# A change to a kernel

A Trainium2 kernel in raw Bass. Each change is traced through the code before it is run; then its result is given, and at the end why.

## The inputs

From the reference program:

~~~python
D_MODEL = 2048
BATCH = 1
SEQ = 256
DEPTH = 1
CHUNK = 64
Q_BLOCK = 128
PLE_DIM = 256
FOX_HEADS = 8
FOX_HEAD_DIM = D_MODEL // 16
GLA_HEADS = 4
GLA_KEY_DIM = D_MODEL // 16
GLA_VAL_DIM = D_MODEL // 8
GLA_GATE_RANK = 16
GLA_GATE_TAU = 16.0
D_FF = ((8 * D_MODEL // 3 + 255) // 256) * 256
EPS = 1e-6
FOX_W = FOX_HEADS * FOX_HEAD_DIM
GLA_KW = GLA_HEADS * GLA_KEY_DIM
GLA_VW = GLA_HEADS * GLA_VAL_DIM
IN_SPLITS = (FOX_W, FOX_W, FOX_W, FOX_HEADS, GLA_KW, GLA_KW, GLA_VW, GLA_VW, GLA_GATE_RANK)
D_IN = sum(IN_SPLITS)
kernel_name = "hybrid_fox_gla_macaron_ple"
_drawn_inputs = setup_inputs
def setup_inputs(seed: int = 0) -> dict:
    key = jax.random.key(seed)
    ks = iter(jax.random.split(key, 32))
    f32 = jnp.float32
    def w(shape, fan_in):
        return jax.random.normal(next(ks), (DEPTH,) + shape, f32) * (fan_in ** -0.5)
    def gain(shape):
        return 1.0 + 0.05 * jax.random.normal(next(ks), shape, f32)
    def bias(shape, mean=0.0, std=0.01):
        return mean + std * jax.random.normal(next(ks), shape, f32)
    return {
        "x": jax.random.normal(next(ks), (BATCH, SEQ, D_MODEL), f32),
        "p": jax.random.normal(next(ks), (DEPTH, BATCH, SEQ, PLE_DIM), f32),
        "ffn1_norm": gain((DEPTH, D_MODEL)),
        "ffn1_w_gate": w((D_MODEL, D_FF), D_MODEL),
        "ffn1_w_up": w((D_MODEL, D_FF), D_MODEL),
        "ffn1_w_down": w((D_FF, D_MODEL), D_FF),
        "mix_norm": gain((DEPTH, D_MODEL)),
        "w_in": w((D_MODEL, D_IN), D_MODEL),
        "fox_forget_bias": bias((DEPTH, FOX_HEADS), mean=3.0, std=0.1),
        "gla_gate_up": w((GLA_GATE_RANK, GLA_KW), GLA_GATE_RANK),
        "gla_gate_bias": bias((DEPTH, GLA_KW)),
        "gla_head_norm": gain((DEPTH, GLA_VAL_DIM)),
        "w_branch_fox": w((FOX_W, D_MODEL), FOX_W),
        "w_branch_gla": w((GLA_VW, D_MODEL), GLA_VW),
        "w_merge_gate": w((D_MODEL, 2 * D_MODEL), D_MODEL),
        "b_merge_gate": bias((DEPTH, 2 * D_MODEL)),
        "w_out": w((D_MODEL, D_MODEL), D_MODEL),
        "ffn2_norm": gain((DEPTH, D_MODEL)),
        "ffn2_w_gate": w((D_MODEL, D_FF), D_MODEL),
        "ffn2_w_up": w((D_MODEL, D_FF), D_MODEL),
        "ffn2_w_down": w((D_FF, D_MODEL), D_FF),
        "ple_norm": gain((DEPTH, D_MODEL)),
        "w_ple_proj": w((PLE_DIM, D_MODEL), PLE_DIM),
        "w_ple_gate": w((D_MODEL, D_MODEL), D_MODEL),
        "final_norm": gain((D_MODEL,)),
    }
def setup_inputs(seed=0):
    import zlib
    import numpy as np
    out = dict(_drawn_inputs(seed))
    spreads = {}
    factors = {'fox_forget_bias': 43.144,
     'gla_gate_bias': 8.0,
     'gla_head_norm': 4.05,
     'b_merge_gate': 8.0,
     'ffn2_norm': 3.282,
     'ple_norm': 143.998}
    for name, (base, spread) in spreads.items():
        noise = np.random.default_rng([zlib.crc32(name.encode()), seed]).standard_normal(out[name].shape)
        drawn = base * np.exp(spread * noise) if base else spread * noise
        out[name] = __import__('jax').numpy.asarray(drawn.astype(out[name].dtype))
    for name, factor in factors.items():
        out[name] = (out[name] * factor).astype(out[name].dtype)
    return out
~~~

## The kernel

This version passes the check below. Parts that the changes do not touch are left out, as marked.

~~~python
from contextlib import ExitStack
import concourse.bass as bass
from concourse import mybir
P = 128
F32 = mybir.dt.float32
F32R = mybir.dt.float32r
ALU = mybir.AluOpType
ACT = mybir.ActivationFunctionType
AX_X = mybir.AxisListType.X
TOK = 256
TT = TOK // P
D = 2048
KD = D // P
# ... lines 14 to 19 left out
DK = 128
# ... lines 21 to 24 left out
EPS = 1e-6
COLS = 512
BK = 2
RING = 4
NEG = -3.0e38
FQ, FK, FV, GQ, GK, GV, GR = 0, 8, 16, 24, 28, 32, 40
# ... lines 31 to 42 left out
PLE_GROUPS = (("E", 0, 0, "acc0"), ("E", 1, 1, "fox"), ("G", 0, 2, "acc2"), ("E", 2, 10, "fox"),
# ... lines 44 to 57 left out
def build(nc, x, p, ffn1_norm, ffn1_w_gate, ffn1_w_up, ffn1_w_down, mix_norm, w_in,
# ... lines 59 to 61 left out
    BLOCK, GROUP, TURN, END = starts()
    x_tm = x[0].rearrange("(t p) d -> p t d", p=P)
    out_tm = out[0].rearrange("(t p) d -> p t d", p=P)
    with ExitStack() as ctx:
        def sb(name, shape, dt=F32):
            return ctx.enter_context(nc.sbuf_tensor(name, shape, dt))
        def shared(*views):
            size, made = 0, []
            for name, shape, dt in views:
                with nc.sbuf_tensor(name, shape, dt) as made_one:
                    made.append(made_one)
# ... lines 73 to 76 left out
            sb(views[0][0] + "_room", [P, size // 4])
            return made
        def sem(name):
            return ctx.enter_context(nc.semaphore(name))
        h = sb("h", [P, TT, D])
        x_hi, x_lo = sb("x_hi", [P, KD, TOK], F32R), sb("x_lo", [P, KD, TOK], F32R)
        slab_r, slab = shared(("slab_r", [P, SLABS, TOK], F32R), ("slab", [P, SLABS, TT, P], F32))
        gates, y_r = shared(("gates", [P, 8, TT, COLS], F32), ("y_r", [P, 2 * KD, TOK], F32R))
        raw = sb("raw", [P, RING, BK, COLS])
        w_hi, w_lo = sb("w_hi", [P, RING, BK, COLS], F32R), sb("w_lo", [P, RING, BK, COLS], F32R)
        scratch = sb("scratch", [P, TT, COLS])
        ident = sb("ident", [P, P])
        later_in_chunk = sb("later_in_chunk", [P, P])
        up_to = sb("up_to", [P, P])
        ones = sb("ones", [P, P])
        behind = sb("behind", [P, TT, TOK])
        causal = sb("causal", [P, 3 * P])
        in_chunk = sb("in_chunk", [P, 2])
        gains_rows = sb("gains_rows", [4 * KD + 2, P])
        gains = sb("gains", [P, 4 * KD + 2])
# ... lines 97 to 102 stand in the diff
        thin_rows = sb("thin_rows", [P, TOK])
        thin_z = sb("thin_z", [P, TT, 2 * THIN_FOX])
        thin_e = sb("thin_e", [P, TT, HEADS])
        log_f = sb("log_f", [P, TT, HEADS])
        qk_t = sb("qk_t", [P, 2 * TOK])
        masked_log_f = sb("masked_log_f", [P, 2, 3, P])
        probs = sb("probs", [P, 3 * P])
        probs_t = sb("probs_t", [P, 3 * P])
        neg_max, row_sum, row_inv = sb("neg_max", [P, 2]), sb("row_sum", [P, 2]), sb("row_inv", [P, 2])
        gq_t = sb("gq_t", [P, 2, TOK])
        state = sb("state", [P, 2, DV])
        decay = sb("decay", [P, GH * 4])
        gla_sumsq, gla_meansq, gla_rstd = sb("gla_sumsq", [P, 2]), sb("gla_meansq", [P, 2]), sb("gla_rstd", [P, 2])
        log_a = gates[:, 7, :, :]
        thin_flat = gates[:, 6, :, :].rearrange("p t c -> p (t c)")
        thin_raw = thin_flat[:, 0:KD * THIN].rearrange("p (k c) -> p k c", k=KD)
# ... lines 119 to 121 left out
        embedding = gates[:, 0:4, :, :]
        final_gain = gates[:, 4:6, :, :].rearrange("p g t c -> p (g t c)")
        p_tm = gates[:, 6, 0, :].rearrange("p (t c) -> p t c", t=TT)
        P_HI, P_LO = 2 * KD - 4, 2 * KD - 2
        acc = [ctx.enter_context(nc.psum_tensor(f"acc{i}", [P, COLS], F32)) for i in range(4)]
        turn_bank = [ctx.enter_context(nc.psum_tensor(f"turn{i}", [P, COLS], F32)) for i in range(2)]
        fox_bank = [ctx.enter_context(nc.psum_tensor(f"fox{i}", [P, COLS], F32)) for i in range(2)]
        raw_full = [sem(f"raw_full{i}") for i in range(RING)]
        hi_split = sem("hi_split")
        lo_split = sem("lo_split")
        multiplied = sem("multiplied")
        read_out = sem("read_out")
        turned = sem("turned")
        turned_hi = sem("turned_hi")
        turned_lo = sem("turned_lo")
        x_full = [sem(f"x_full{i}") for i in range(KD // BK)]
        first_gains_full, gains_full = sem("first_gains_full"), sem("gains_full")
        gains_turned, gains_ready = sem("gains_turned"), sem("gains_ready")
        ident_ready, consts = sem("ident_ready"), sem("consts")
        pool_chain = sem("pool_chain")
        silu_done = sem("silu_done")
        sumsq_done = sem("sumsq_done")
        meansq_done, rstd_done = sem("meansq_done"), sem("rstd_done")
        sigmoid_done = sem("sigmoid_done")
        dve_chain = sem("dve_chain")
        act_chain = sem("act_chain")
        thin_full, thin_zeroed, thin_hi_done, thin_lo_done = (sem(n) for n in ("thin_full", "thin_zeroed", "thin_hi_done", "thin_lo_done"))
        thin_copied, thin_turned = sem("thin_copied"), sem("thin_turned")
        thin_mult, thin_scaled, thin_neg, thin_log = (sem(n) for n in ("thin_mult", "thin_scaled", "thin_neg", "thin_log"))
        log_f_done, down_turned, down_ready = sem("log_f_done"), sem("down_turned"), sem("down_ready")
        decay_mult, decay_log, log_a_done = sem("decay_mult"), sem("decay_log"), sem("log_a_done")
        suffix_mult, suffix_exp, k_decayed = sem("suffix_mult"), sem("suffix_exp"), sem("k_decayed")
        bias_full = [sem("bias_full0"), sem("bias_full1")]
        fox_turned, fox_qk, fox_masked, fox_scored = (sem(n) for n in ("fox_turned", "fox_qk", "fox_masked", "fox_scored"))
        fox_max, fox_exp, fox_probs, fox_probs_turned = (sem(n) for n in ("fox_max", "fox_exp", "fox_probs", "fox_probs_turned"))
        fox_probs_t, fox_mixed, fox_y_hi, fox_y_lo = (sem(n) for n in ("fox_probs_t", "fox_mixed", "fox_y_hi", "fox_y_lo"))
        gla_q_turned, gla_q_ready, gla_kv, gla_state = (sem(n) for n in ("gla_q_turned", "gla_q_ready", "gla_kv", "gla_state"))
        gla_read, gla_squares, gla_means, gla_rstds = (sem(n) for n in ("gla_read", "gla_squares", "gla_means", "gla_rstds"))
        gla_y, gla_y_turned, gla_y_hi, gla_y_lo = (sem(n) for n in ("gla_y", "gla_y_turned", "gla_y_hi", "gla_y_lo"))
        tail_full = sem("tail_full")
        embedded = sem("embedded")
# ... lines 163 to 170 stand in the diff
        block = ctx.enter_context(nc.Block())
        @block.sync
        def _(sp):
            def slot_free(blk):
                sp.wait_ge(lo_split, blk - RING + 1)
            def load(blk, src):
                if blk >= RING:
                    slot_free(blk)
                sp.dma_start(raw[:, blk % RING, :, :], src.rearrange("(k p) c -> p k c", p=P))\
                  .then_inc(raw_full[blk % RING], 32)
            def load_pair(slot, j, w_gate, w_up, col):
                half = COLS // 2
                for w, at in ((w_gate, 0), (w_up, half)):
                    sp.dma_start(raw[:, slot, :, at:at + half],
                                 w[0, BK * P * j:BK * P * (j + 1), bass.ds(col, half)]
                                 .rearrange("(k p) c -> p k c", p=P)).then_inc(raw_full[slot], 16)
            def feed_forward(up, down, w_gate, w_up, w_down, kt0, kts):
                b, n = BLOCK[up], PHASES[up][0]
                first = 1 if b == 0 else 0
                if first:
                    for j in range(8):
                        piece = slice(BK * P * j, BK * P * (j + 1))
                        sp.dma_start(h[:, :, piece], x_tm[:, :, piece]).then_inc(x_full[j], 16)
                        if j >= RING:
                            slot_free(j)
                        load_pair(j % RING, j, w_gate, w_up, 0)
                with sp.Fori(first, n) as i:
                    for j in range(8):
                        slot_free(b + 8 * i + j)
                        load_pair(j % RING, j, w_gate, w_up, kt0 * P + i * (COLS // 2))
                b = BLOCK[down]
                for c in range(4):
                    for j in range(kts // BK):
                        r = (kt0 + BK * j) * P
                        load(b + c * (kts // BK) + j, w_down[0, r:r + BK * P, COLS * c:COLS * (c + 1)])
            def plain(blk, w, row, col):
                load(blk, w[0, row:row + BK * P, col:col + COLS])
            feed_forward("up1a", "down1a", ffn1_w_gate, ffn1_w_up, ffn1_w_down, 0, HALF_KT[0])
            feed_forward("up1b", "down1b", ffn1_w_gate, ffn1_w_up, ffn1_w_down, HALF_KT[0], HALF_KT[1])
            for g in range(12):
                col = COLS * g + (HEADS if g >= 6 else 0)
                for j in range(8):
                    plain(BLOCK["project"] + 8 * g + j, w_in, BK * P * j, col)
            for g in range(8):
                for j in range(8):
                    plain(BLOCK["merge"] + 8 * g + j, w_merge_gate, BK * P * j, COLS * g)
            for c in range(4):
                for n, w in enumerate((w_branch_fox, w_branch_gla)):
                    for j in range(4):
                        plain(BLOCK["branch"] + 8 * c + 4 * n + j, w, BK * P * j, COLS * c)
            for g in range(4):
                for j in range(8):
                    plain(BLOCK["out"] + 8 * g + j, w_out, BK * P * j, COLS * g)
            feed_forward("up2a", "down2a", ffn2_w_gate, ffn2_w_up, ffn2_w_down, 0, HALF_KT[0])
            feed_forward("up2b", "down2b", ffn2_w_gate, ffn2_w_up, ffn2_w_down, HALF_KT[0], HALF_KT[1])
            for kind, c, first, _ in PLE_GROUPS:
                if kind == "E":
                    plain(BLOCK["ple"] + first, w_ple_proj, 0, COLS * c)
                else:
# ... lines 230 to 241 stand in the diff
                nc.gpsimd.affine_select(out=ap, in_=ap, pattern=pattern, compare_op=op, fill=fill,
                                        base=base, channel_multiplier=channel).then_inc(pool_chain, 1)
            nc.gpsimd.memset(ident[:], 0.0).then_inc(pool_chain, 1)
            pool.wait_ge(pool_chain, 1)
            select(ident[:], [[-1, P]], 0, 1, 1.0, ALU.not_equal)
            pool.wait_ge(pool_chain, 2)
            nc.gpsimd.memset(meansq[:], 1.0).then_inc(ident_ready, 1)
            pool.dma_start(gains_rows[KD:2 * KD, :], mix_norm[0].rearrange("(k p) -> k p", p=P)).then_inc(gains_full, 16)
            pool.dma_start(gains_rows[2 * KD:3 * KD, :], ffn2_norm[0].rearrange("(k p) -> k p", p=P)).then_inc(gains_full, 16)
            pool.dma_start(gains_rows[3 * KD:4 * KD, :], ple_norm[0].rearrange("(k p) -> k p", p=P)).then_inc(gains_full, 16)
            pool.dma_start(gains_rows[4 * KD:4 * KD + 2, :], gla_head_norm[0].rearrange("(k p) -> k p", p=P)).then_inc(gains_full, 16)
            nc.gpsimd.memset(ones[:], 1.0).then_inc(pool_chain, 1)
            nc.gpsimd.memset(up_to[:], 1.0).then_inc(pool_chain, 1)
            nc.gpsimd.memset(later_in_chunk[:], 1.0).then_inc(pool_chain, 1)
            nc.gpsimd.memset(behind[:], 1.0).then_inc(pool_chain, 1)
# ... lines 257 to 278 left out
            def root(n):
                pool.wait_ge(meansq_done, n + 1)
                nc.gpsimd.tensor_tensor(rstd[:], meansq[:], minus_half[:], ALU.pow).then_inc(rstd_done, 1)
            def load_bias(g):
                if g >= 2:
                    pool.wait_ge(read_out, GROUP["merge"] + g - 1)
                pool.dma_start(merge_bias[:, g % 2, :],
                               b_merge_gate[0:1, COLS * g:COLS * (g + 1)].to_broadcast([P, COLS]))\
                    .then_inc(bias_full[g % 2], 16)
            def mask_log_f(head):
# ... lines 289 to 291 left out
                for n, (mask, t) in enumerate(((up_to, 0), (ones, 0), (up_to, 1))):
                    nc.gpsimd.tensor_scalar(m[:, n, :], mask[:], log_f[:, t, head:head + 1], None, ALU.mult)\
# ... lines 294 to 299 left out
            mask_log_f(0)
            mask_log_f(1)
            for g in range(1, 8):
                if g % 2 == 0:
                    pool.wait_ge(gla_means, g // 2)
                    nc.gpsimd.tensor_tensor(gla_rstd[:], gla_meansq[:], minus_half[:], ALU.pow).then_inc(gla_rstds, 1)
                if g + 1 < 8:
                    load_bias(g + 1)
                    mask_log_f(g + 1)
            pool.wait_ge(gla_means, 4)
            nc.gpsimd.tensor_tensor(gla_rstd[:], gla_meansq[:], minus_half[:], ALU.pow).then_inc(gla_rstds, 1)
            root(2)
            pool.wait_ge(multiplied, BLOCK["down2b"])
            pool.dma_start(p_tm, p[0, 0].rearrange("(t p) c -> p t c", p=P)).then_inc(tail_full, 16)
            pool.dma_start(final_gain, final_norm.rearrange("(a d) -> a d", a=1).to_broadcast([P, D])).then_inc(tail_full, 16)
# ... lines 315 to 321 stand in the diff
            chain = [0]
            def after_own(ins):
                chain[0] += 1
                ins.then_inc(act_chain, 1)
                act.wait_ge(act_chain, chain[0])
            def split(blk, slot, full):
                act.wait_ge(raw_full[slot], 32 * full)
                if not isinstance(blk, int) or blk >= RING:
                    act.wait_ge(multiplied, blk - RING + 1)
                nc.scalar.activation(w_hi[:, slot, :, :], raw[:, slot, :, :], ACT.Copy).then_inc(hi_split, 1)
            def splits(blk, j0, j1, full=None):
                for j in range(j0, j1):
                    if full is None:
                        split(blk + j, (blk + j) % RING, (blk + j) // RING + 1)
                    else:
                        split(blk + j, j % RING, full + j // RING)
            def turn_gained(t, hi, kt, gain):
                act.wait_ge(turned, t + 1)
                for k in range(2):
                    last = nc.scalar.activation(hi[:, kt + k, :], turn_bank[t % 2][:, k * TOK:(k + 1) * TOK],
                                                ACT.Copy, scale=gains[:, gain + kt + k:gain + kt + k + 1])
                last.then_inc(turned_hi, 1)
            def turn_plain(t, bank, out_ap):
                act.wait_ge(turned, t + 1)
                nc.scalar.activation(out_ap, turn_bank[bank][:, :].rearrange("p (k c) -> p k c", k=2), ACT.Copy)\
                    .then_inc(turned_hi, 1)
            def square_tile(c, t):
                made = nc.scalar.activation(scratch[:, t, :], h[:, t, COLS * c:COLS * (c + 1)], ACT.Square,
                                            accum_out=sumsq[:, t, c:c + 1])
                if t == TT - 1:
                    made.then_inc(sumsq_done, 1)
# ... lines 353 to 355 left out
            def silu(g, first_bank, n):
                act.wait_ge(multiplied, g)
                for t in range(TT):
                    last = nc.scalar.activation(scratch[:, t, 0:TOK], acc[first_bank + t][:, 0:TOK], ACT.Silu,
                                                scale=rstd[:, t:t + 1])
# ... lines 361 to 408 left out
            act.dma_start(gains_rows[0:KD, :], ffn1_norm[0].rearrange("(k p) -> k p", p=P)).then_inc(first_gains_full, 16)
# ... lines 410 to 415 left out
            for j in range(1, 8):
                split(b + j, j % RING, j // RING + 1)
                turn_gained(j, x_hi, 2 * j, 0)
                for c, t in {2: [(0, 0)], 3: [(0, 1)], 4: [(1, 0)], 5: [(1, 1)], 6: [(2, 0), (2, 1)],
                             7: [(3, 0), (3, 1)]}.get(j, []):
                    if t == 0:
                        act.wait_ge(x_full[2 * c], 16)
                        act.wait_ge(x_full[2 * c + 1], 16)
                        if c > 0:
                            act.wait_ge(sumsq_done, c)
# ... lines 426 to 447 left out
            def project_out(after, bank, slab0, func=ACT.Copy):
                act.wait_ge(multiplied, after)
                for t in range(TT):
                    last = nc.scalar.activation(slab[:, bass.ds(slab0, 4), t, :],
                                                acc[bank + t][:, :].rearrange("p (s c) -> p s c", s=4),
                                                func, scale=rstd[:, t:t + 1])
# ... lines 454 to 460 left out
            nc.scalar.activation(thin_w[:, :, THIN_FOX:THIN_FOX + HEADS], thin_raw[:, :, 0:HEADS], ACT.Copy).then_inc(thin_hi_done, 1)
# ... lines 462 to 474 left out
            nc.scalar.activation(thin_rows[:], fox_bank[0][:, 0:TOK], ACT.Copy).then_inc(thin_copied, 1)
# ... lines 476 to 497 left out
            nc.scalar.activation(decay[:], turn_bank[0][:, 0:4 * GH], ACT.Exp, scale=1.0 / TAU).then_inc(suffix_exp, 1)
            splits(start, 7, 8)
            def fox_qk_copy(head):
                act.wait_ge(fox_turned, head + 1)
                nc.scalar.activation(qk_t[:, 0:TOK], fox_bank[0][:, 0:TOK], ACT.Copy, scale=DH ** -0.5)
                nc.scalar.activation(qk_t[:, TOK:], fox_bank[0][:, TOK:], ACT.Copy).then_inc(fox_qk, 1)
            def fox_exponentials(head):
                act.wait_ge(fox_max, head + 1)
                for n, sl in enumerate((slice(0, P), slice(P, 3 * P))):
                    last = nc.scalar.activation(probs[:, sl], probs[:, sl], ACT.Exp, bias=neg_max[:, n:n + 1],
                                                accum_out=row_sum[:, n:n + 1])
                last.then_inc(fox_exp, 1)
            def fox_probs_copy(head):
                act.wait_ge(fox_probs_turned, head + 1)
                nc.scalar.activation(probs_t[:], fox_bank[0][:, 0:3 * P], ACT.Copy).then_inc(fox_probs_t, 1)
            def fox_result(head):
                act.wait_ge(fox_mixed, head + 1)
                nc.scalar.activation(slab_r[:, FQ + head, :], fox_bank[1][:, 0:TOK], ACT.Copy).then_inc(fox_y_hi, 1)
            def gla_queries(pair):
                act.wait_ge(gla_q_turned, pair + 1)
                nc.scalar.activation(gq_t[:], turn_bank[0][:, :].rearrange("p (h c) -> p h c", h=2), ACT.Copy,
                                     scale=DK ** -0.5).then_inc(gla_q_ready, 1)
# ... lines 520 to 525 left out
            def gla_result(n):
# ... lines 527 to 529 left out
                for d in range(2):
                    s = GR + 4 * pair + d
                    last = nc.scalar.activation(slab_r[:, s:s + 3:2, t * P:(t + 1) * P], turned_y[:, :, d, :], ACT.Copy,
                                                scale=gains[:, 4 * KD + d:4 * KD + d + 1])
# ... lines 534 to 556 left out
            def gate_sigmoid(n):
                nc.scalar.activation(gates[:, n, :, :], gates[:, n, :, :], ACT.Sigmoid).then_inc(sigmoid_done, 1)
# ... lines 559 to 600 left out
            def ple_gate(c):
                _, _, first, banks = next(x for x in PLE_GROUPS if x[:2] == ("G", c))
                if c > 0:
                    act.wait_ge(gained, TT * c)
                act.wait_ge(multiplied, BLOCK["ple"] + first + 8)
                for t in range(TT):
                    nc.scalar.activation(scratch[:, t, :], ple_banks[banks][t][:, :], ACT.Sigmoid,
                                         scale=rstd[:, t:t + 1]).then_inc(sigmoid_done, 1)
            def ple_embedding(c):
                _, _, first, banks = next(x for x in PLE_GROUPS if x[:2] == ("E", c))
                act.wait_ge(multiplied, BLOCK["ple"] + first + 1)
                for t in range(TT):
                    last = nc.scalar.activation(embedding[:, c, t, :], ple_banks[banks][t][:, :], ACT.Copy)
                last.then_inc(embedded, 1)
            def square_last(c):
                act.wait_ge(sumsq_done, 16 + c)
                for t in range(TT):
                    act.wait_ge(gained, 2 * c + t + 1)
                    last = nc.scalar.activation(turn_bank[t][:, :], h[:, t, COLS * c:COLS * (c + 1)], ACT.Square,
                                                accum_out=sumsq[:, t, c:c + 1])
                last.then_inc(sumsq_done, 1)
# ... lines 622 to 626 left out
            turn_rows("down2b", 3, x_hi, 3 * KD)
            splits(b, 6, 13)
            act.wait_ge(rstd_done, 4)
            ple_gate(0)
            splits(b, 13, 14)
            ple_embedding(2)
            splits(b, 14, 16)
            square_last(0)
            splits(b, 16, 22)
            ple_gate(1)
            splits(b, 22, 23)
            ple_embedding(3)
            splits(b, 23, 25)
            square_last(1)
            splits(b, 25, 31)
            ple_gate(2)
            splits(b, 31, 33)
            square_last(2)
# ... lines 645 to 662 stand in the diff
            def after_own(ins):
                chain[0] += 1
                ins.then_inc(dve_chain, 1)
                dve.wait_ge(dve_chain, chain[0])
            def split(blk, slot):
                dve.wait_ge(hi_split, blk + 1)
                nc.vector.tensor_tensor(w_lo[:, slot, :, :], raw[:, slot, :, :], w_hi[:, slot, :, :].bitcast(F32),
                                        ALU.subtract).then_inc(lo_split, 1)
            def splits(blk, j0, j1, slot0=None):
                for j in range(j0, j1):
                    split(blk + j, (blk + j) % RING if slot0 is None else (slot0 + j) % RING)
            def turn_gained(t, hi, lo, kt, gain):
                dve.wait_ge(turned_hi, t + 1)
                for k in range(2):
                    last = nc.vector.scalar_tensor_tensor(
                        out=lo[:, kt + k, :], in0=turn_bank[t % 2][:, k * TOK:(k + 1) * TOK],
                        scalar=gains[:, gain + kt + k:gain + kt + k + 1], in1=hi[:, kt + k, :].bitcast(F32),
                        op0=ALU.mult, op1=ALU.subtract)
                last.then_inc(turned_lo, 1)
            def turn_plain(t, bank, hi_ap, lo_ap):
                dve.wait_ge(turned_hi, t + 1)
                nc.vector.tensor_tensor(lo_ap, turn_bank[bank][:, :].rearrange("p (k c) -> p k c", k=2),
                                        hi_ap.bitcast(F32), ALU.subtract).then_inc(turned_lo, 1)
            def mean_square(n):
                dve.wait_ge(sumsq_done, 4 * n + 4)
                after_own(nc.vector.tensor_reduce(meansq[:], sumsq[:], AX_X, ALU.add))
                nc.vector.tensor_scalar(meansq[:], meansq[:], 1.0 / D, EPS, ALU.mult, ALU.add).then_inc(meansq_done, 1)
# ... lines 690 to 716 left out
            def rows_out(name, c, after, factor):
                dve.wait_ge(multiplied, after)
                for t in range(TT):
                    rows = h[:, t, COLS * c:COLS * (c + 1)]
# ... lines 721 to 751 left out
            nc.vector.tensor_copy(gains[:, 0:KD], fox_bank[0][:, 0:KD]).then_inc(gains_ready, 1)
# ... lines 753 to 802 left out
            nc.vector.tensor_copy(down_t[0:RANK, :], fox_bank[1][0:RANK, 2 * P:2 * P + TOK]).then_inc(down_ready, 1)
# ... lines 804 to 817 left out
            def merge_out(g, after):
                dve.wait_ge(multiplied, after)
# ... lines 820 to 825 left out
            def fox_mask_max(head):
# ... lines 827 to 830 left out
                nc.vector.tensor_scalar(neg_max[:], neg_max[:], -1.0, None, ALU.mult).then_inc(fox_max, 1)
# ... lines 832 to 841 left out
            def gla_update(g):
                pair, c = g // 4, g % 4
                dve.wait_ge(gla_kv, g + 1)
                for hh in range(2):
# ... lines 846 to 848 left out
                    else:
                        at = (2 * pair + hh) * 4 + c
# ... lines 851 to 854 left out
            def gla_mean(n):
                dve.wait_ge(gla_squares, n + 1)
                nc.vector.tensor_scalar(gla_meansq[:], gla_sumsq[:], 1.0 / DV, EPS, ALU.mult, ALU.add).then_inc(gla_means, 1)
# ... lines 858 to 866 left out
            def gla_result(n):
# ... lines 868 to 870 left out
                for d in range(2):
                    at, of = GV + 4 * pair + d, GR + 4 * pair + d
# ... lines 873 to 898 left out
            def branch_a_out(c, after):
                dve.wait_ge(multiplied, after)
                dve.wait_ge(sigmoid_done, 2 * c + 1)
# ... lines 902 to 904 left out
            def branch_b_out(c, after):
                dve.wait_ge(multiplied, after)
                dve.wait_ge(sigmoid_done, 2 * c + 2)
# ... lines 908 to 910 left out
                nc.vector.tensor_tensor(gates[:, c, :, :], gates[:, c, :, :], gates[:, 4 + c, :, :], ALU.add).then_inc(read_out, 1)
            def turn_merged(c):
                for k in range(2):
                    t, kt = TURN["branch"] + 2 * c + k, 4 * c + 2 * k
# ... lines 915 to 957 left out
            turn_rows("out", 3, y_r, y_r[:, KD:, :], 2 * KD)
# ... lines 959 to 963 left out
            second_part("up2b", "down2b", "down2a", x_hi, x_lo, 3 * KD, True)
            def ple_out(c):
                dve.wait_ge(embedded, c + 1)
                columns = slice(COLS * c, COLS * (c + 1))
                for t in range(TT):
                    dve.wait_ge(sigmoid_done, 8 + TT * c + t + 1)
                    after_own(nc.vector.tensor_tensor(scratch[:, t, :], embedding[:, c, t, :], scratch[:, t, :], ALU.mult))
                    after_own(nc.vector.tensor_tensor(h[:, t, columns], h[:, t, columns], scratch[:, t, :], ALU.add))
                    nc.vector.tensor_tensor(embedding[:, c, t, :], h[:, t, columns], final_gain[:, columns], ALU.mult)\
                        .then_inc(gained, 1)
            b = BLOCK["ple"]
            splits(b, 0, 4)
            rows_out("down2b", 3, b, 0.5)
            splits(b, 4, 6)
            turn_rows("down2b", 3, x_hi, x_lo, 3 * KD)
            mean_square(3)
            splits(b, 6, 13)
            dve.wait_ge(tail_full, 32)
            ple_out(0)
            splits(b, 13, 22)
            ple_out(1)
# ... lines 985 to 1005 stand in the diff
                for j in range(j0, j1):
                    slot = (blk + j) % RING if slot0 is None else (slot0 + j) % RING
                    if tiles:
                        tiles(j)
                    pe.wait_ge(lo_split, blk + j + 1)
                    for k in range(BK):
                        kt = BK * j + k
                        for t in range(TT):
                            tok = slice(t * P, (t + 1) * P)
                            to = (banks or acc[bank:bank + TT])[t][:, :]
                            nc.tensor.matmul(to, hi(kt)[:, tok], w_hi[:, slot, k, :], start=kt == 0, stop=False)
                            nc.tensor.matmul(to, hi(kt)[:, tok], w_lo[:, slot, k, :], start=False, stop=False)
                            last = nc.tensor.matmul(to, lo(kt)[:, tok], w_hi[:, slot, k, :], start=False,
                                                    stop=kt == BK * nb - 1)
                    last.then_inc(multiplied, 1)
            def bank_free(group):
                pe.wait_ge(read_out, group - 1)
            def of(hi_tensor, lo_tensor, hi0=0, lo0=0):
                return (lambda kt: hi_tensor[:, hi0 + kt, :]), (lambda kt: lo_tensor[:, lo0 + kt, :])
            def turn(t, bank, tile):
                if not isinstance(t, int) or t >= 2:
                    pe.wait_ge(turned_lo, t - 1)
                for k in range(2):
                    for tok in range(TT):
                        at = k * TOK + tok * P
                        last = nc.tensor.transpose(turn_bank[bank][:, at:at + P], tile(k, tok), ident[:])
                last.then_inc(turned, 1)
            def turn_rows(name, c):
                pe.wait_ge(read_out, GROUP[name] + c + 1)
                for n in range(2):
                    t = TURN[name] + 2 * c + n
                    turn(t, t % 2, lambda k, tok: h[:, tok, (4 * c + 2 * n + k) * P:(4 * c + 2 * n + k + 1) * P])
# ... lines 1038 to 1040 left out
            def tiles_of(first_turn):
                return lambda j: pe.wait_ge(turned_lo, first_turn + j + 1)
# ... lines 1043 to 1057 left out
            def down_groups(up, down, kts, turns, turn_p=False):
                b, g, n, nb = BLOCK[down], GROUP[down], PHASES[up][0], kts // BK
                hi, lo = of(slab_r, slab_r, 0, kts)
                for c in range(4):
                    start, bank = b + nb * c, 2 * (c % 2)
                    bank_free(g + c)
                    tiles = tiles_of(TURN[up]) if c == 0 else None
# ... lines 1065 to 1076 left out
            nc.tensor.transpose(fox_bank[0][:, 0:KD], gains_rows[0:KD, :], ident[0:KD, 0:KD]).then_inc(gains_turned, 1)
# ... lines 1078 to 1080 left out
            x_of = of(x_hi, x_lo)
# ... lines 1082 to 1098 left out
            def after_rows(name, phase, hi_lo):
                start = BLOCK[phase]
                tiles = tiles_of(TURN[name])
# ... lines 1102 to 1114 left out
            for kt in range(KD):
                to = fox_bank[0][:, 0:TOK]
# ... lines 1117 to 1121 left out
            for t in range(TT):
                to, rows = fox_bank[1][:, t * P:t * P + P // 2], thin_rows[:, t * P:(t + 1) * P]
# ... lines 1124 to 1147 left out
            for hd in range(GH):
                for t in range(TT):
                    at = hd * 4 + 2 * t
# ... lines 1151 to 1154 left out
            def fox_turn(head):
# ... lines 1156 to 1160 left out
                for n, s in enumerate((FQ + head, FK + head)):
                    for t in range(TT):
                        at = n * TOK + t * P
# ... lines 1164 to 1182 left out
            def fox_mix(head):
# ... lines 1184 to 1186 left out
                nc.tensor.matmul(fox_bank[1][:, P:TOK], slab[:, FV + head, 1, :], probs_t[:, TOK:],
                                 start=False, stop=True, skip_group_check=True).then_inc(fox_mixed, 1)
            def gla_turn_queries(pair):
                if pair > 0:
                    pe.wait_ge(gla_state, 4)
                for hh in range(2):
                    for t in range(TT):
                        at = hh * TOK + t * P
                        last = nc.tensor.transpose(turn_bank[0][:, at:at + P], slab[:, GQ + 2 * pair + hh, t, :], ident[:])
                last.then_inc(gla_q_turned, 1)
            def gla_products(g):
                pair, c = g // 4, g % 4
                rows, t = chunk_rows(c)
# ... lines 1200 to 1210 left out
            def gla_read_state(g):
                c = g % 4
                rows, t = chunk_rows(c)
# ... lines 1214 to 1216 left out
                for hh in range(2):
                    at = t * P + rows.start
# ... lines 1219 to 1221 left out
            def gla_turn_result(n):
# ... lines 1223 to 1225 left out
                for hh in range(2):
                    for d in range(2):
                        at = (2 * hh + d) * P
# ... lines 1229 to 1256 left out
            for c in range(4):
                start = b + 8 * c
                bank_free(g0 + 2 * c)
                tiles = (lambda j: pe.wait_ge(fox_y_lo, 2 * j + 2)) if c == 0 else None
# ... lines 1261 to 1270 left out
                tiles = (lambda j: pe.wait_ge(gla_y_lo, 2 if j < 2 else 4)) if c == 0 else None
                blocks(start + 4, 2, *gla_of, 0, 4, 4, tiles=tiles)
            b, g0o = BLOCK["out"], GROUP["out"]
            for c in range(4):
                start, bank = b + 8 * c, 2 * (c % 2)
                bank_free(g0o + c)
                tiles = tiles_of(TURN["branch"]) if c == 0 else None
                blocks(start, bank, *x_of, 0, 2, 8, tiles=tiles)
                if c > 0:
                    turn_rows("out", c - 1)
                blocks(start, bank, *x_of, 2, 3, 8, tiles=tiles)
                if c == 0:
                    turn_merged(3)
                blocks(start, bank, *x_of, 3, 8, 8, tiles=tiles)
            y_of = of(y_r, y_r, 0, KD)
# ... lines 1286 to 1289 left out
            blocks(BLOCK["up2b"], 0, *y_of, 0, 8, 8)
            up_groups("up2b", *y_of)
            down_groups("up2b", "down2b", HALF_KT[1], True, True)
            p_of = of(y_r, y_r, P_HI, P_LO)
            for kind, c, first, banks in PLE_GROUPS:
                start, at = BLOCK["ple"] + first, ple_banks[banks]
                if kind == "E":
                    if c == 0:
                        pe.wait_ge(turned_lo, TURN["p"] + 1)
                        bank_free(GROUP["ple"])
                    elif c > 1:
                        pe.wait_ge(embedded, c)
                    blocks(start, 0, *p_of, 0, 1, 1, banks=at)
                    if c == 1:
                        turn_rows("down2b", 3)
                else:
                    if c == 1:
# ... lines 1307 to 1324 stand in the diff
        "w_branch_gla", "w_merge_gate", "b_merge_gate", "w_out", "ffn2_norm", "ffn2_w_gate",
        "ffn2_w_up", "ffn2_w_down", "ple_norm", "w_ple_proj", "w_ple_gate", "final_norm"]
def kernel(**inputs):
    import numpy as np
    import concourse.bacc as bacc
    from concourse.bass_utils import run_bass_kernel_spmd
    nc = bacc.Bacc("TRN2", target_bir_lowering=False, num_devices=1)
    arrays, args = {}, []
    for name in _INS:
        a = np.ascontiguousarray(inputs[name])
        arrays[f"in_{name}"] = a
        args.append(nc.dram_tensor(f"in_{name}", a.shape, mybir.dt.from_np(a.dtype), kind="ExternalInput").ap())
    args.append(nc.dram_tensor("out_0", (1, TOK, D), F32, kind="ExternalOutput").ap())
    build(nc, *args)
    r = run_bass_kernel_spmd(nc, [arrays], core_ids=[0])
    return r.results[0]["out_0"]
~~~

## The check

Each version is built for the chip and then run in the instruction-level simulator with its race detector on. The run must end, and the outputs must be finite and agree with the reference within bounds. A version can fail by a data race, a semaphore race, a deadlock, NaN or inf, wrong values, a read of memory that it has not written, or a refusal by the build. The simulator fills memory that was never written with NaN and refuses most reads of bytes that still belong to an earlier tile. The race detector takes semaphore waits and drains, with what follows from them, as order. Queue order serves between TensorE's matmuls and transposes, except in the row-tile case below; on another engine it does not order a compute instruction's write after an earlier compute instruction's read, whatever the distance. It also counts as data races, when nothing orders them, two engines on one PSUM bank and 32-partition quadrant, reads included; two matmuls from different row tiles of one tiling mode into one bank and quadrant; and two Pool instructions in which different Q7 cores both read or both write the same 16 partitions, the cores being counted from each operand's start partition. A wait on an engine's compute instruction covers its earlier compute instructions. Most reads of SBUF or PSUM bytes last written under another tensor's name are refused, padding included.

## Change 1, to the kernel above

~~~diff
--- before.py
+++ after.py
@@ -97,6 +97,7 @@
         minus_half = sb("minus_half", [P, 2])
         sumsq = sb("sumsq", [P, TT, 4])
         meansq = sb("meansq", [P, TT])
+        mean_part, last_squares, final_rstd = sb("mean_part", [P, TT]), sb("last_squares", [P, 4]), sb("final_rstd", [P, TT])
         rstd = sb("rstd", [P, TT])
         merge_bias = sb("merge_bias", [P, 2, COLS])
         forget_bias = sb("forget_bias", [P, HEADS])
@@ -163,8 +164,10 @@
         gained = sem("gained")
         last_gate = sem("last_gate")
         final_rows, final_squares = sem("final_rows"), sem("final_squares")
-        final_means, final_rstds = sem("final_means"), sem("final_rstds")
-        out_ready_act, out_ready_dve, stored = sem("out_ready_act"), sem("out_ready_dve"), sem("stored")
+        final_parts, final_means, final_rstds = sem("final_parts"), sem("final_means"), sem("final_rstds")
+        out_ready_act, out_ready_dve, stored, stored_act = (sem(n) for n in ("out_ready_act", "out_ready_dve", "stored", "stored_act"))
+        LAST = ((0, slice(0, COLS)), (1, slice(0, 3 * P)), (1, slice(3 * P, COLS)))
+        last_banks = (acc[0][:, :], acc[1][:, 0:3 * P], fox_bank[0][:, 0:P])
         ple_banks = {"acc0": acc[0:2], "acc2": acc[2:4], "fox": fox_bank}
         def chunk_rows(c):
             return slice((c % 2) * CHUNK, (c % 2) * CHUNK + CHUNK), c // 2
@@ -230,12 +233,12 @@
                     for j in range(8):
                         plain(BLOCK["ple"] + first + j, w_ple_gate, BK * P * j, COLS * c)
             for t in range(TT):
-                for n in range(2):
-                    for ready, c in ((out_ready_act, n), (out_ready_dve, 2 + n)):
-                        sp.wait_ge(ready, 2 * t + n + 1)
-                        columns = slice(COLS * c, COLS * (c + 1))
-                        sp.dma_start(out_tm[:, t, columns], h[:, t, columns]).then_inc(stored, 16)
-            sp.wait_ge(stored, 16 * 4 * TT)
+                for ready, count, c in ((out_ready_dve, 2 * t + 1, 2), (out_ready_act, t + 1, 0), (out_ready_dve, 2 * t + 2, 3)):
+                    sp.wait_ge(ready, count)
+                    columns = slice(COLS * c, COLS * (c + 1))
+                    sp.dma_start(out_tm[:, t, columns], h[:, t, columns]).then_inc(stored, 16)
+            sp.wait_ge(stored, 16 * 3 * TT)
+            sp.wait_ge(stored_act, 16 * TT)
         @block.gpsimd
         def _(pool):
             def select(ap, pattern, base, channel, fill, op=ALU.is_ge):
@@ -315,7 +318,7 @@
             root(3)
             for t in range(TT):
                 pool.wait_ge(final_means, t + 1)
-                nc.gpsimd.tensor_tensor(rstd[:, t:t + 1], meansq[:, t:t + 1], minus_half[:, t:t + 1], ALU.pow)\
+                nc.gpsimd.tensor_tensor(final_rstd[:, t:t + 1], mean_part[:, t:t + 1], minus_half[:, t:t + 1], ALU.pow)\
                     .then_inc(final_rstds, 1)
         @block.scalar
         def _(act):
@@ -645,18 +648,33 @@
             splits(b, 33, 36)
             act.wait_ge(gained, TT * 3)
             act.wait_ge(sumsq_done, 16 + 3)
-            for t in range(TT):
-                act.wait_ge(last_gate, t + 1)
-                nc.scalar.activation(scratch[:, t, :], ple_banks[PLE_GROUPS[-1][3]][t][:, :], ACT.Sigmoid,
+            def last_sigmoid(n):
+                t, cols = LAST[n]
+                act.wait_ge(last_gate, n + 1)
+                nc.scalar.activation(scratch[:, t, cols], last_banks[n], ACT.Sigmoid,
                                      scale=rstd[:, t:t + 1]).then_inc(sigmoid_done, 1)
-                act.wait_ge(final_rows, t + 1)
-                nc.scalar.activation(turn_bank[t][:, :], h[:, t, 3 * COLS:], ACT.Square,
-                                     accum_out=sumsq[:, t, 3:4]).then_inc(final_squares, 1)
-                act.wait_ge(gained, TT * 3 + t + 1)
-                act.wait_ge(final_rstds, t + 1)
-                for c in (0, 1):
-                    nc.scalar.activation(h[:, t, COLS * c:COLS * (c + 1)], embedding[:, c, t, :], ACT.Copy,
-                                         scale=rstd[:, t:t + 1]).then_inc(out_ready_act, 1)
+            def last_square(n):
+                t, cols = LAST[n]
+                act.wait_ge(final_rows, n + 1)
+                nc.scalar.activation(turn_bank[t][:, cols], h[:, t, 3 * COLS + cols.start:3 * COLS + cols.stop], ACT.Square,
+                                     scale=D ** -0.5, accum_out=last_squares[:, n:n + 1]).then_inc(final_squares, 1)
+            def last_scale(t, c):
+                return nc.scalar.activation(h[:, t, COLS * c:COLS * (c + 1)], embedding[:, c, t, :], ACT.Copy,
+                                            scale=final_rstd[:, t:t + 1])
+            last_sigmoid(0)
+            last_square(0)
+            act.wait_ge(final_rstds, 1)
+            last_scale(0, 0).then_inc(out_ready_act, 1)
+            last_sigmoid(1)
+            after_own(last_scale(0, 1))
+            act.dma_start(out_tm[:, 0, COLS:2 * COLS], h[:, 0, COLS:2 * COLS]).then_inc(stored_act, 16)
+            last_sigmoid(2)
+            last_square(1)
+            last_square(2)
+            act.wait_ge(final_rstds, 2)
+            last_scale(1, 0).then_inc(out_ready_act, 1)
+            after_own(last_scale(1, 1))
+            act.dma_start(out_tm[:, 1, COLS:2 * COLS], h[:, 1, COLS:2 * COLS]).then_inc(stored_act, 16)
         @block.vector
         def _(dve):
             chain = [0]
@@ -985,21 +1003,36 @@
             splits(b, 22, 31)
             ple_out(2)
             splits(b, 31, 36)
-            for t in range(TT):
-                rows = h[:, t, 3 * COLS:]
-                dve.wait_ge(sigmoid_done, 8 + TT * 3 + t + 1)
-                after_own(nc.vector.tensor_tensor(scratch[:, t, :], embedding[:, 3, t, :], scratch[:, t, :], ALU.mult))
-                nc.vector.tensor_tensor(rows, rows, scratch[:, t, :], ALU.add).then_inc(final_rows, 1)
-                dve.wait_ge(final_rows, t + 1)
-                nc.vector.tensor_tensor(embedding[:, 3, t, :], rows, final_gain[:, 3 * COLS:], ALU.mult).then_inc(gained, 1)
-                dve.wait_ge(final_squares, t + 1)
-                after_own(nc.vector.tensor_reduce(meansq[:, t:t + 1], sumsq[:, t, :], AX_X, ALU.add))
-                nc.vector.tensor_scalar(meansq[:, t:t + 1], meansq[:, t:t + 1], 1.0 / D, EPS, ALU.mult, ALU.add)\
-                    .then_inc(final_means, 1)
+            def last_rows(n):
+                t, cols = LAST[n]
+                rows = h[:, t, 3 * COLS + cols.start:3 * COLS + cols.stop]
+                dve.wait_ge(sigmoid_done, 8 + TT * 3 + n + 1)
+                after_own(nc.vector.tensor_tensor(scratch[:, t, cols], embedding[:, 3, t, cols], scratch[:, t, cols], ALU.mult))
+                nc.vector.tensor_tensor(rows, rows, scratch[:, t, cols], ALU.add).then_inc(final_rows, 1)
+            def last_mean(n):
+                t = LAST[n][0]
+                dve.wait_ge(final_squares, n + 1)
+                return nc.vector.tensor_tensor(mean_part[:, t:t + 1], mean_part[:, t:t + 1], last_squares[:, n:n + 1], ALU.add)
+            def last_scales(t):
                 dve.wait_ge(final_rstds, t + 1)
-                for c in (2, 3):
-                    nc.vector.tensor_scalar(h[:, t, COLS * c:COLS * (c + 1)], embedding[:, c, t, :], rstd[:, t:t + 1],
-                                            None, ALU.mult).then_inc(out_ready_dve, 1)
+                nc.vector.tensor_scalar(h[:, t, 2 * COLS:3 * COLS], embedding[:, 2, t, :], final_rstd[:, t:t + 1],
+                                        None, ALU.mult).then_inc(out_ready_dve, 1)
+                dve.wait_ge(final_rows, t * (t + 1) + 1)
+                nc.vector.scalar_tensor_tensor(out=h[:, t, 3 * COLS:], in0=h[:, t, 3 * COLS:], scalar=final_rstd[:, t:t + 1],
+                                               in1=final_gain[:, 3 * COLS:], op0=ALU.mult, op1=ALU.mult)\
+                    .then_inc(out_ready_dve, 1)
+            dve.wait_ge(sumsq_done, 16 + 3)
+            after_own(nc.vector.tensor_reduce(meansq[:], sumsq[:, :, 0:3], AX_X, ALU.add))
+            nc.vector.tensor_scalar(mean_part[:], meansq[:], 1.0 / D, EPS, ALU.mult, ALU.add).then_inc(final_parts, 1)
+            last_rows(0)
+            dve.wait_ge(final_parts, 1)
+            last_mean(0).then_inc(final_means, 1)
+            last_scales(0)
+            last_rows(1)
+            last_rows(2)
+            after_own(last_mean(1))
+            last_mean(2).then_inc(final_means, 1)
+            last_scales(1)
         @block.tensor
         def _(pe):
             def blocks(blk, bank, hi, lo, j0, j1, nb, slot0=None, tiles=None, banks=None):
@@ -1307,18 +1340,25 @@
                         pe.wait_ge(embedded, 1)
                     if c > 1:
                         pe.wait_ge(sigmoid_done, 8 + TT * (c - 1))
-                    blocks(start, 0, *x_of, 0, 8 if c < 3 else 4, 8, tiles=tiles_of(TURN["down2b"]) if c == 0 else None,
-                           banks=at)
-            for t in range(TT):
+                    if c < 3:
+                        blocks(start, 0, *x_of, 0, 8, 8, tiles=tiles_of(TURN["down2b"]) if c == 0 else None, banks=at)
+            def last_block(blk, t, cols, to):
                 tok = slice(t * P, (t + 1) * P)
+                pe.wait_ge(lo_split, blk + 1)
+                for k in range(BK):
+                    kt, slot = KD - BK * (END - blk) + k, blk % RING
+                    nc.tensor.matmul(to, x_hi[:, kt, tok], w_hi[:, slot, k, cols], start=kt == 0, stop=False)
+                    nc.tensor.matmul(to, x_hi[:, kt, tok], w_lo[:, slot, k, cols], start=False, stop=False)
+                    made = nc.tensor.matmul(to, x_lo[:, kt, tok], w_hi[:, slot, k, cols], start=False, stop=kt == KD - 1)
+                return made
+            pe.wait_ge(embedded, 4)
+            for blk in range(END - 8, END - RING):
+                for (t, cols), to in zip(LAST, last_banks):
+                    last = last_block(blk, t, cols, to)
+                last.then_inc(multiplied, 1)
+            for (t, cols), to in zip(LAST, last_banks):
                 for blk in range(END - RING, END):
-                    pe.wait_ge(lo_split, blk + 1)
-                    for k in range(BK):
-                        kt, slot = KD - BK * (END - blk) + k, blk % RING
-                        nc.tensor.matmul(at[t][:, :], x_hi[:, kt, tok], w_hi[:, slot, k, :], start=False, stop=False)
-                        nc.tensor.matmul(at[t][:, :], x_hi[:, kt, tok], w_lo[:, slot, k, :], start=False, stop=False)
-                        last = nc.tensor.matmul(at[t][:, :], x_lo[:, kt, tok], w_hi[:, slot, k, :], start=False,
-                                                stop=kt == KD - 1)
+                    last = last_block(blk, t, cols, to)
                 last.then_inc(last_gate, 1)
 _INS = ["x", "p", "ffn1_norm", "ffn1_w_gate", "ffn1_w_up", "ffn1_w_down", "mix_norm", "w_in",
         "fox_forget_bias", "gla_gate_up", "gla_gate_bias", "gla_head_norm", "w_branch_fox",
~~~

### Trace

1. The hunks in order.
 - SBUF: adds `mean_part` [P,2], `last_squares` [P,4], `final_rstd` [P,2].
 - Semaphores: adds `final_parts` and `stored_act`. `LAST` names three pieces: (t0, 0:512), (t1, 0:384), (t1, 384:512). `last_banks` puts them in acc0, acc1[0:384] and fox0[0:128].
 - SP: three stores per t, then waits `stored` 96 and `stored_act` 32.
 - Pool: pow reads `mean_part` and writes `final_rstd`.
 - ACT: `last_sigmoid`, `last_square`, `last_scale`, and two DMAs issued by ACT.
 - DVE: partial mean first, then `last_rows`, `last_mean`, `last_scales`.
 - PE: the last gate group moves to `last_block`, with `pe.wait_ge(embedded, 4)` before it.

2. Space. The new tensors hold 8+16+8 bytes per partition. Even with padding, growth is small. Two more semaphores join a list of well over a hundred names; the core has 256, of which some are reserved.

3. PE accumulation. Blocks END-8..END-5 use kt = 16-2*(END-blk)+k, so blk=END-8 gives 0,1 and END-5 gives 6,7; END-4..END-1 give 8..15. start falls at kt 0 only, stop at kt 15. Three groups lie in three separate banks (acc0, acc1, fox0), so no first_mm clears another's bits. `multiplied` rises once per block for the first four blocks, as the old `blocks(...,0,4,8)` did. The last four blocks raised nothing in `multiplied` before either. Output width 384 or 128 matches `w_hi[..., cols]`.

4. Are the banks free at kt 0? Is the last group's former bank acc0, acc2 or fox? `PLE_GROUPS` is partly hidden: E0 acc0, E1 fox, G0 acc2 at first=2, E2 fox at 10. By the ACT split order, G1 follows at 11..18, E3 at 19, G2 at 20..27, G3 at 28..35. E2 used fox; E3's bank is hidden. `embedded` 4 means all four embedding copies by ACT are finished, covering E banks. G1 or G2 may use acc0. Before G2 the PE waits `sigmoid_done >= 8+2*1`=10, hence G0's sigmoids. Before G3 (c=3) it waits 8+2*2=12, hence G0 and G1 sigmoids. G2's sigmoids (13, 14) are not waited on.

5. Does G2 sit in acc0 or fox? If G1 were in acc0, E0's copy (`embedded` 1) must precede it, and `if c == 1: pe.wait_ge(embedded, 1)` says exactly that. So G1 sits in acc0. G2 waits G0's sigmoids (10), so it reuses acc2, G0's bank. G3 waits G1's sigmoids (12), so it reuses acc0. E2 waits embedded 2 and sits in fox after E1; E3 waits embedded 3, for fox again. G3 in acc0/acc1 is ordered by sigmoid_done 12, and fox0 by embedded 4. Each bank is clear.

6. Is `rstd` still live? Pool formerly overwrote `rstd`; now `final_rstd` is separate, so late sigmoids read an intact `rstd`.

7. ACT order and sigmoid counts. 8+6=14 before the tail. `last_sigmoid(n)` raises 15, 16, 17; `last_rows(n)` waits 14+n+1. These match. `last_sigmoid(0)` waits last_gate 1. Scratch[:,t] is written after `gained` 6, so DVE's earlier reads are ordered.

8. PSUM for `last_square`: it writes turn_bank[t][:, cols], ACT only. Earlier users: the waits `gained` 6 and `sumsq_done` 19 remain, and `square_last` already wrote those banks from ACT. WAW on ACT itself: `sumsq_done` 19 covers the square of c=2. Pieces 1 and 2 use disjoint columns. Acc1 is read by ACT while PE writes fox0, a different bank; acc0 is read while PE writes acc1. The final PE loop finishes each piece before the next, and ACT reads only after its piece.

9. `sumsq_done` 19: is it reached before DVE's tail wait? `mean_square` counts 4n+4, so n=3 gives 16, and square_last(0..2) give 17..19. ACT emits the third after `gained` 6, raised by `ple_out(2)`, before the DVE wait. ACT then runs splits 33..36, and DVE runs splits 31..36 before the wait, so DVE lo splits need hi splits which ACT issues after square_last(2), itself waiting gained 6 from ple_out(2), already done. No cycle. sumsq[:, :, 0:3] columns 0..2 are covered. The write of `meansq` needs Pool's root(3) read finished: DVE has waited `sigmoid_done` 10 and later, and those sigmoids follow ACT's `rstd_done` 4. Ordered.

10. DVE chain. `meansq` reduce, own wait, `mean_part` write raises final_parts 1. Then `last_rows(0)`; the wait `final_parts` 1; `last_mean(0)` waits final_squares 1 and adds last_squares[:,0] to mean_part[:,0]. In place at the same element, elementwise. Scale: Square(D^-0.5 * h) sums h²/D; EPS was added once. Correct value.
 - t1: last_mean(1), own wait, last_mean(2) raises final_means 2. last_mean(2) reads mean_part[:,1] after the own wait. final_squares 2 and 3 come in ACT order.

11. Pool: pow(mean_part, minus_half) after final_means t+1. Does Pool t=0 reading column 0 overlap DVE writing column 1? Different bytes. `minus_half` is [P,2], set early.

12. `last_scales`. t=0: final_rows count 0*1+1=1, t=1: 1*2+1=3. In-place h[:,0,3*512:] = h*final_rstd*gain. Same-engine RAW on h: final_rows wait covers it. WAR: `last_square(0)` reads h; DVE reaches here after final_rstds 1, which follows final_squares 1. For t=1, final_squares 3 was waited on. embedding[:,2,t] was written by ple_out(2), raised `gained`; is that a DVE wait on its own write? DVE waited `sigmoid_done` 15, and ACT's sigmoid 0 comes after its wait on `gained` 6, so it is transitively ordered. The target h[:, t, 1024:1536] was read by DVE's ple_out product (also `gained`) and by square_last(2), before sumsq_done 19. Ordered.

13. ACT `last_scale`: writes h[:,t,0:512] and 512:1024 from embedding[:,0/1], after `gained` 6. ACT's earlier reads of h by square_last are covered by sumsq_done 19. PE's transposes of h finished long before: x_hi was consumed. embedding[:,3] was written by ACT copies; DVE reads it after embedded 4? `last_rows` has no wait on `embedded`, but sigmoid_done 15 on ACT is later than that copy, and a wait on an engine's compute instruction covers its earlier compute instructions. Holds.

14. `last_rows` scratch WAW/WAR on DVE: `scratch[:, t, cols]` is written in place after ACT's sigmoid, then after_own. For n=1 and n=2 the columns are disjoint. ACT's sigmoid(2) at scratch[:,1,384:512] is disjoint from DVE's n=1 at 0:384. rows written earlier: ple_out touched columns of c<3; h columns 3 were last written by `rows_out("down2b",3)`, long ordered through read_out and the turns.

15. ACT DMA: `after_own(last_scale(0,1))` uses act_chain with count chain[0], so the DMA follows the completed write. `chain` is the ACT function's existing counter. The second does the same. Is act_chain incremented elsewhere without counting? Only through after_own in printed lines. Distinct semaphores `stored` and `stored_act` have one issuing engine each; waits are for the full 96 and 32.

16. SP order: dve 1, act 1, dve 2 for t=0, then 3, 2, 4. out_ready_dve rises 2 per t, out_ready_act 1 per t. The act count for c=0 is raised before last_scale(0,1). `final_squares` deadlock question: ACT's last_sigmoid(2) precedes last_square(1), which needs final_rows 2; DVE's last_rows(1) needs sigmoid 16, issued before. ACT last_scale(0,0) needs final_rstds 1, from DVE final_means 1, before last_rows(1). No cycle. PE's embedded 4 needs ple_embedding(3) at ACT between splits 22 and 23, which needs E3's block, before G2. Fine.

17. Operand legality: scalar_tensor_tensor with a [P,1] scalar and fp32 SBUF inputs is used already; ACT Square with immediate scale and accum_out is a normal activate form. The matmul on fp32r slices of 384 and 128 columns keeps 4-byte alignment.

18. Forecast: no fault survives. The riskiest new access is `last_block` starting in fox0 while ACT might still read an embedding bank; `pe.wait_ge(embedded, 4)` closes it, and acc0/acc1 rest on the `sigmoid_done` wait for G1 with a partly hidden table. The version should pass.

Verdict before the run: it passes the check (chance of passing: 80 in 100).

### Result

The version passed the check. It also gave the right result on a Trainium2 chip.

## Why change 1 passed

A near version failed with a data race:

~~~text
PsumBankConflict: PSUM bank conflict (core 0): Activation READ(acc1) and the earlier PE WRITE(acc1) both use PSUM bank 1, partitions 0-31, and nothing orders them: the earlier instruction is PE instruction #10036 and engine Activation is only synchronized with PE instructions through #10016.
Prior Instruction I-13618 :  PE Matmult out=[dt.float32@acc1_set+384:[[512, 128], [1, 128]]] in=[dt.float32r@w_lo_set+3456:[[4096, 128], [1, 128]], dt.float32r@x_hi_set+3712:[[4096, 128], [1, 128]]] start_tensor_calc=False stop_tensor_calc=False tile_size=(128, 128) tile_position=(0, 0) 
[cut]
~~~

From that version to this one:

~~~diff
--- before.py
+++ after.py
@@ -168,4 +168,5 @@
         out_ready_act, out_ready_dve, stored, stored_act = (sem(n) for n in ("out_ready_act", "out_ready_dve", "stored", "stored_act"))
         LAST = ((0, slice(0, COLS)), (1, slice(0, 3 * P)), (1, slice(3 * P, COLS)))
+        last_banks = (acc[0][:, :], acc[1][:, 0:3 * P], fox_bank[0][:, 0:P])
         ple_banks = {"acc0": acc[0:2], "acc2": acc[2:4], "fox": fox_bank}
         def chunk_rows(c):
@@ -651,5 +652,5 @@
                 t, cols = LAST[n]
                 act.wait_ge(last_gate, n + 1)
-                nc.scalar.activation(scratch[:, t, cols], ple_banks[PLE_GROUPS[-1][3]][t][:, cols], ACT.Sigmoid,
+                nc.scalar.activation(scratch[:, t, cols], last_banks[n], ACT.Sigmoid,
                                      scale=rstd[:, t:t + 1]).then_inc(sigmoid_done, 1)
             def last_square(n):
@@ -1340,19 +1341,23 @@
                     if c > 1:
                         pe.wait_ge(sigmoid_done, 8 + TT * (c - 1))
-                    blocks(start, 0, *x_of, 0, 8 if c < 3 else 4, 8, tiles=tiles_of(TURN["down2b"]) if c == 0 else None,
-                           banks=at)
-            for t, cols in LAST:
-                closed = cols.start > 0
+                    if c < 3:
+                        blocks(start, 0, *x_of, 0, 8, 8, tiles=tiles_of(TURN["down2b"]) if c == 0 else None, banks=at)
+            def last_block(blk, t, cols, to):
                 tok = slice(t * P, (t + 1) * P)
+                pe.wait_ge(lo_split, blk + 1)
+                for k in range(BK):
+                    kt, slot = KD - BK * (END - blk) + k, blk % RING
+                    nc.tensor.matmul(to, x_hi[:, kt, tok], w_hi[:, slot, k, cols], start=kt == 0, stop=False)
+                    nc.tensor.matmul(to, x_hi[:, kt, tok], w_lo[:, slot, k, cols], start=False, stop=False)
+                    made = nc.tensor.matmul(to, x_lo[:, kt, tok], w_hi[:, slot, k, cols], start=False, stop=kt == KD - 1)
+                return made
+            pe.wait_ge(embedded, 4)
+            for blk in range(END - 8, END - RING):
+                for (t, cols), to in zip(LAST, last_banks):
+                    last = last_block(blk, t, cols, to)
+                last.then_inc(multiplied, 1)
+            for (t, cols), to in zip(LAST, last_banks):
                 for blk in range(END - RING, END):
-                    pe.wait_ge(lo_split, blk + 1)
-                    for k in range(BK):
-                        kt, slot = KD - BK * (END - blk) + k, blk % RING
-                        nc.tensor.matmul(at[t][:, cols], x_hi[:, kt, tok], w_hi[:, slot, k, cols], start=False, stop=False,
-                                         skip_group_check=closed)
-                        nc.tensor.matmul(at[t][:, cols], x_hi[:, kt, tok], w_lo[:, slot, k, cols], start=False, stop=False,
-                                         skip_group_check=closed)
-                        last = nc.tensor.matmul(at[t][:, cols], x_lo[:, kt, tok], w_hi[:, slot, k, cols], start=False,
-                                                stop=kt == KD - 1, skip_group_check=closed)
+                    last = last_block(blk, t, cols, to)
                 last.then_inc(last_gate, 1)
 _INS = ["x", "p", "ffn1_norm", "ffn1_w_gate", "ffn1_w_up", "ffn1_w_down", "mix_norm", "w_in",
~~~

The place most likely to break is token tile 1 of the last gate group, now cut into two pieces, `(1, slice(0, 3 * P))` and `(1, slice(3 * P, COLS))`. ACT's sigmoid of the first piece waits only for `last_gate` 2, while PE is free to go on with the second.

The near version kept both pieces in one bank: its matmuls wrote `at[t][:, cols]` and ACT read `ple_banks[PLE_GROUPS[-1][3]][t][:, cols]`. Its message shows this pair: an Activation read of acc1 against a PE write at `acc1_set+384`, 128 columns wide, unordered. The columns are disjoint, but the PSUM page of the Trainium skill states that two engines collide by bank and 32-partition quadrant, whatever the columns.

Here `last_banks = (acc[0][:, :], acc[1][:, 0:3 * P], fox_bank[0][:, 0:P])` moves the third piece to fox0, so PE writes fox0 while ACT reads acc1. Since that piece now accumulates in another bank, its whole sum runs there: `last_block` opens it with `start=kt == 0`. The wait `pe.wait_ge(embedded, 4)` comes after all four embedding copies, so ACT no longer reads fox0.

The trace in hindsight. Step 8 decided it: "Acc1 is read by ACT while PE writes fox0, a different bank".

Step 2 has a false count: the printed code made 89 semaphores before the change and makes 91 after it, not "well over a hundred"; its conclusion, that they fit, stands.

Step 9 has a false count: "`mean_square` counts 4n+4, so n=3 gives 16" is right as a wait, but its "splits 33..36" are `splits(b, 33, 36)`, blocks 33 to 35; DVE's `splits(b, 31, 36)` likewise ends at 35.

Steps 4 and 5 rest on the partly hidden `PLE_GROUPS` and infer the later banks; the message naming acc1 supports the last group's bank. Step 15 rests on printed uses of `act_chain` only, and step 9's `root(3)` order is not all printed: left out are, among others, the calls of `root(0)` and `root(1)` that make its `rstd_done` count 4 and the calls of `gate_sigmoid` that raise `sigmoid_done` to 8. Step 17's "is used already" is not shown for two SBUF inputs: the printed `scalar_tensor_tensor` in `turn_gained` takes `in0` from PSUM. The pass settles these doubts for the simulator; the reported chip result was right too.

To carry over. When one matmul output is split so that an engine reads the first part while TensorE still writes the rest, check that the parts lie in different PSUM banks or quadrants, since disjoint columns do not separate them.
